# A change to a kernel

A Trainium2 kernel in raw Bass. Each change is traced through the code before it is run; then its result is given, and at the end why.

## The inputs

From the reference program:

~~~python
D_MODEL = 1024
BATCH = 1
SEQ = 256
DEPTH = 2
N_MIXERS = 3
GRID_W = 64
Q_BLOCK = 128
EPS = 1e-6
D_FF = 2816
FFN_RES = 0.5
DIFF_HEAD_DIM = 64
DIFF_HEADS = D_MODEL // (2 * DIFF_HEAD_DIM)
ROPE_THETA = 500000.0
ROPE_DIMS = DIFF_HEAD_DIM // 4
NA_HEAD_DIM = 64
NA_HEADS = D_MODEL // NA_HEAD_DIM
NA_WIN_H = 8
NA_WIN_W = 16
GQA_HEAD_DIM = 64
GQA_Q_HEADS = D_MODEL // GQA_HEAD_DIM
GQA_KV_HEADS = GQA_Q_HEADS // 4
AXIAL_THETA = 10000.0
N_A = len(range(0, DEPTH, N_MIXERS))
N_B = len(range(1, DEPTH, N_MIXERS))
N_C = len(range(2, DEPTH, N_MIXERS))
DEPTH_2 = 1
HEAD_DIM = 64
N_MOBA_HEADS = 8
N_FOX_HEADS = 8
MOBA_WIDTH = N_MOBA_HEADS * HEAD_DIM
FOX_WIDTH = N_FOX_HEADS * HEAD_DIM
MOBA_BLOCK = 256
MOBA_TOPK = 3
Q_CHUNK = 128
ROPE_DIM = HEAD_DIM // 4
D_FF_2 = 11 * D_MODEL // 4
CONV_WIDTH = 3
NORM_EPS = 1e-6
N_BRANCH = 2
NEG_INF = -1e30
IN_SPLITS = (MOBA_WIDTH, MOBA_WIDTH, MOBA_WIDTH, FOX_WIDTH, FOX_WIDTH, FOX_WIDTH, N_FOX_HEADS, N_BRANCH * D_MODEL)
def setup_inputs(seed=0):
    out = dict(first_inputs(seed))
    for name, value in second_inputs(seed + 1).items():
        if name != "x":
            out[name + "_2"] = value
    return out
def setup_inputs(seed=0):
    import zlib
    import numpy as np
    out = dict(_drawn_inputs(seed))
    spreads = {}
    factors = {'attn_norm_g_2': 8.0,
     'b_forget_2': 8.0,
     'b_gate_2': 5.538,
     'moba_q_norm_g_2': 8.0,
     'moba_k_norm_g_2': 8.0,
     'fox_q_norm_g_2': 8.0,
     'fox_k_norm_g_2': 8.0,
     'ffn_norm_g_2': 6.829,
     'ffn_conv_b_2': 8.0}
    for name, (base, spread) in spreads.items():
        noise = np.random.default_rng([zlib.crc32(name.encode()), seed]).standard_normal(out[name].shape)
        drawn = base * np.exp(spread * noise) if base else spread * noise
        out[name] = __import__('jax').numpy.asarray(drawn.astype(out[name].dtype))
    for name, factor in factors.items():
        out[name] = (out[name] * factor).astype(out[name].dtype)
    return out
~~~

## The kernel

This version passes the check below. Parts that the changes do not touch are left out, as marked.

~~~python
from contextlib import ExitStack
import concourse.bass as bass
from concourse import mybir
F32 = mybir.dt.float32
F32R = mybir.dt.float32r
ALU = mybir.AluOpType
ACT = mybir.ActivationFunctionType
AX_X = mybir.AxisListType.X
P = 128
S = 256
NT = S // P
D = 1024
KT = D // P
# ... lines 14 to 19 left out
UP = KT // 2
# ... lines 21 to 24 left out
GR = S // GW
NAH = 16
MASKED = -1e30
TAPS = 3
NAP = 16
SPLIT = (0, 1, 3, 4, 5, 7, 8, 11)
XB = [sum(8 if q in SPLIT else 4 for q in range(r)) for r in range(12)]
C_ID, C_ROPE, C_WIN, C_CAUS, C_TRI, C_FLIP, C_HEAD, C_END = 0, 128, 192, 256, 384, 896, 1024, 1032
B_ATTN, B_FFN, B_SUB, B_CONV, B_END = 0, 8, 16, 17, 17 + 4 * 22
def build(nc, x, norm_g, ffn1_wg, ffn1_wu, ffn1_wd, ffn2_wg, ffn2_wu, ffn2_wd, diff_w_in, diff_w_out,
# ... lines 35 to 37 left out
          ffn_conv_b_2, w_ffn_down_2, const_pack, out):
    ctx = ExitStack()
    with ctx:
        def sb(name, shape, dt=F32):
            return ctx.enter_context(nc.sbuf_tensor(name, shape, dt))
        def sem(name):
            return ctx.enter_context(nc.semaphore(name))
# ... lines 45 to 48 left out
        xhi = sb("xhi", [P, KT, S], F32R)
        xlo = sb("xlo", [P, KT, S], F32R)
        thi = sb("thi", [P, 2, S], F32R)
        tlo = sb("tlo", [P, 2, S], F32R)
        qkv = sb("qkv", [P, NT, 3 * D])
        qT = sb("qT", [P, KT, S])
        kT = sb("kT", [P, KT, S])
        osb = sb("osb", [P, NT, D])
        kT1 = osb[:].rearrange("p t (k s) -> p (t k) s", s=S)
        sqa = sb("sqa", [P, D])
        aux = sb("aux", [P, 8192])
        gpost = sb("gpost", [P, D])
        ex = sb("ex", [P, 3, 2, S])
        aT = sb("aT", [P, 2, 4, P])
        cst = sb("cst", [P, C_END])
        rowsA = sqa[0:96, 0:P]
        rowsB = sqa[0:B_END, P:2 * P]
        o_sb = qkv[:, :, 0:D]
        gA = sb("gA", [P, 96])
        gB = sb("gB", [P, B_END])
        qkg = sb("qkg", [P, 4, HD])
        lamv = sb("lamv", [P, 4, HD])
        lamp = sb("lamp", [P, 2, HD])
        lam = sb("lam", [P, 8])
        nh = sb("nh", [P, 32])
        ssx = sb("ssx", [P, NT])
        rx = sb("rx", [P, NT])
        ssy = sb("ssy", [P, NT, 2])
        ry = sb("ry", [P, NT])
        sso = sb("sso", [P, NT, 32])
        ro = sb("ro", [P, NT, 32])
        nmx = sb("nmx", [P, 2, 2])
        rs = sb("rs", [P, NT, 16])
        ri = sb("ri", [P, NT, 16])
        wf = sb("wf", [P, KT, 8])
        wfx = sb("wfx", [P, KT, 16], F32R)
        bfg = sb("bfg", [P, 8])
        lf = sb("lf", [P, 3, NT, 8])
        lf4 = aux[:, 6144:6144 + NT * P].rearrange("p (t c) -> p t c", t=NT)
        cB = aux[:, 6144 + S:6144 + 2 * S]
        cH = thi[:, 0]
        cL = thi[:, 1]
        cR = [(xhi, xlo)[hd // 4][:, UP + hd % 4] for hd in range(8)]
        wgt = sb("wgt", [P, 2])
        cw = sb("cw", [P, 4, 2])
        ident = cst[:, C_ID:C_ID + P]
        rope = cst[:, C_ROPE:C_ROPE + 64].rearrange("p (t c) -> p t c", t=NT)
        win = cst[:, C_WIN:C_WIN + GW]
        flip = cst[:, C_FLIP:C_FLIP + P]
        caus = cst[:, C_CAUS:C_CAUS + P]
        tri = cst[:, C_TRI:C_TRI + 2 * S].rearrange("p (t c) -> p t c", t=NT)
        silu = qkv[:, 0, 0:512].rearrange("p (t c) -> p t c", t=NT)
        hs = qkv[:, 0, 512:1024].rearrange("p (t c) -> p t c", t=NT)
        ug = qkv[:, 0, 1024:2048].rearrange("p (t c) -> p t c", t=NT)
        cv0 = qkv[:, 1, 0:512].rearrange("p (f c) -> p f c", f=2)
        cv1 = qkv[:, 1, 512:1024].rearrange("p (f c) -> p f c", f=2)
        cv2 = qkv[:, 1, 1024:1536].rearrange("p (f c) -> p f c", f=2)
        nab = aux[:, :].rearrange("p (t h c) -> p t h c", t=NT, h=NAH)
        gates = aux[:, 0:4096].rearrange("p (t c) -> p t c", t=NT)
        bgate = aux[:, 4096:6144]
        head_row = cst[:, C_HEAD:C_HEAD + 8]
        sq4 = [sqa[:]] + [qT[:, 4 * i:4 * i + 4, :].rearrange("p k c -> p (k c)") for i in range(2)] + [sqa[:]]
        thiB, tloB = xhi[:, KT - 2:KT], xlo[:, KT - 2:KT]
        junk = ex[:].rearrange("p a b c -> p (a b c)")[:, 0:D]
        pad = qT[0:120, :, :].rearrange("p k c -> p (k c)")[:, 0:254].rearrange("p (a c) -> p a c", a=2)
        ps = ctx.enter_context(nc.psum_tensor("ps", [P, 8, 512], F32))
        Y, Z = 0, 4
        scratch = nc.dram_tensor("rpb_scratch", (240, 127), F32, kind="Internal").ap()
        s_dma = [sem(f"unit_landed{i}") for i in range(RING)]
        s_hi = sem("hi_done")
        s_lo = sem("lo_done")
        s_used = sem("unit_used")
        s_cst = sem("ident_landed")
        s_cst2 = sem("consts_landed")
        s_rowsB = sem("rowsB_landed")
        s_yt = sem("y_bank_done")
        s_x = [sem(f"x_landed{i}") for i in range(3)]
        s_rows = sem("rows_landed")
        s_nh = sem("half_exponent_set")
        s_gT = sem("gains_transposed")
        s_gev = sem("gains_ready")
        s_gp = sem("post_gain_landed")
        s_src = sem("xt_source_ready")
        s_tr = sem("xt_transposed")
        s_xh = sem("xt_hi")
        s_xl = sem("xt_lo")
        s_ssx = sem("pre_norm_sum")
        s_rx = sem("pre_norm_rstd")
        s_si = sem("silu_done")
        s_hc = sem("hidden_ready")
        s_ht = sem("hidden_transposed")
        s_hth = sem("hidden_hi")
        s_htl = sem("hidden_lo")
        s_ssy = sem("post_norm_sum")
        s_ry = sem("post_norm_rstd")
        s_qa = sem("chunk_evac_act")
        s_qv = sem("chunk_evac_dve")
        s_qr = sem("qkv_ready")
        s_qt = sem("qk_transposed")
        s_qta = sem("qT_ready")
        s_ktv = sem("kT_ready")
        s_kta = sem("kT1_ready")
        s_kz = sem("kT_rest_zero")
        s_sc = sem("scores_done")
        s_mx = sem("max_done")
        s_ex = sem("exp_done")
        s_a = sem("probs_ready")
        s_at = sem("probs_transposed")
        s_ate = sem("probsT_ready")
        s_pv = sem("pv_done")
        s_sq = sem("head_squares")
        s_ss = sem("head_sums")
        s_ro = sem("head_rstd")
        s_v = sem("dve_step")
        s_p = sem("pool_step")
        s_pad = sem("pad_set")
        s_rp = sem("rpb_landed")
        s_scr = sem("scratch_written")
        s_nab = sem("bias_landed")
        s_nar = sem("bias_ready")
        s_lam = sem("lambda_landed")
        s_lsum = sem("lambda_sums")
        s_lexp = sem("lambda_exp")
        s_b2 = sem("block2_small_landed")
        s_aux2 = sem("block2_aux_landed")
        s_wf = sem("forget_weights_landed")
        s_wfh = sem("forget_hi")
        s_wfl = sem("forget_lo")
        s_fz = sem("forget_logits")
        s_fe = sem("forget_act")
        s_fv = sem("forget_dve")
        s_fc = sem("forget_cumsum")
        s_fh = sem("forget_cumsum_hi")
        s_fr = sem("forget_terms_ready")
        s_one = sem("forget_ones_set")
        s_fcv = sem("forget_rows_ready")
        s_sub = sem("sublayer_gain_ready")
        s_g = sem("gate_logits")
        s_sg = sem("gates_ready")
        s_cw = sem("conv_taps")
        s_ug = sem("up_copied")
        s_ut = sem("up_transposed")
        s_c0 = sem("conv_tap2")
        s_c1 = sem("conv_tap1")
        s_cc = sem("conv_hidden")
        s_t1 = sem("conv_tap1_half")
        s_si2 = sem("conv_silu")
        s_out = sem("out_written")
        block = ctx.enter_context(nc.Block())
        def bank(b, t=0, w=2):
            return ps[:, b:b + w, :].rearrange("p b c -> p (b c)")
        def used(n0):
            return RING + n0 + 1
# ... lines 202 to 208 left out
        def hi(act, n0, it=0):
# ... lines 210 to 214 left out
            nc.scalar.copy(whi[:, s], raw[:, s]).then_inc(s_hi, 1)
        def lo(dve, n0, it=0):
# ... lines 217 to 258 left out
        def turn_half(pe, r, t, b):
# ... lines 260 to 265 left out
            for k in range(4):
                ins = nc.tensor.transpose(turned(t, 4 * b + k), h[:, t, (4 * b + k) * P:(4 * b + k + 1) * P], ident)
# ... lines 268 to 304 left out
        def col_unit(pe, n0, it, j, banks):
            s = slot(n0)
            pe.wait_ge(s_lo, RING + n0 + 1 + RING * it)
            for i in range(2):
                k = 2 * j + i
                last = mm3([ps[:, b] for b in banks], xhi[:, k], xlo[:, k], s, i, k == 0, k == KT - 1)
            last.then_inc(s_used, 1)
        def row_unit(pe, n0, it, ahi, alo, base, start, stop, between=None):
# ... lines 313 to 341 left out
        def keep_warm(pe, count, out_):
            for _ in range(count):
                nc.tensor.matmul(out_, ident, ident, start=True, stop=True)
        def turn_out(pe, r, src, half, base, step, reverse=False):
            for t in range(NT):
                pe.wait_ge(s_src, 4 * (r - 1) + 2 * half + t + 1)
                for k in range(UP):
                    o = ps[:, base + step * t, k * P:(k + 1) * P]
                    a = src[:, t, (UP * half + k) * P:(UP * half + k + 1) * P]
                    ins = nc.tensor.matmul(o, a, flip, start=True, stop=True) if reverse else nc.tensor.transpose(o, a, ident)
# ... lines 352 to 383 left out
        def gainA(layer, j):
            return lambda k: gA[:, (layer * 6 + j) * KT + k:(layer * 6 + j) * KT + k + 1]
# ... lines 386 to 486 left out
        def gate_up(pe, n0, it, units=range(UP)):
# ... lines 488 to 526 left out
        def ffn_pe(pe, f, n0, r, nr, mid=None):
            b = NCH * f
            def hidden_t(c):
                pe.wait_ge(s_hc, 2 * b + 2 * c + 2)
                for j in range(2):
                    for t in range(NT):
                        ins = nc.tensor.transpose(ps[:, Z + 2 + j, t * P:(t + 1) * P],
                                                  hs[:, t, j * P:(j + 1) * P], ident)
                ins.then_inc(s_ht, 1)
            ffn_pe_with(pe, f, n0, r, hidden_t, nr=nr, mid=mid)
        def ffn_act(act, f, n0, r):
# ... lines 538 to 543 left out
            def hidden(c, j):
                if j == 0:
                    act.wait_ge(s_ht, b + c + 1)
                if isinstance(c, int) and c == LAST:
                    nc.scalar.copy(thiB[:, j], ps[:, Z + 2 + j, 0:S]).then_inc(s_hth, 1)
                    return
                rows_used(act, n0, c, j)
                nc.scalar.copy(thi[:, j], ps[:, Z + 2 + j, 0:S]).then_inc(s_hth, 1)
# ... lines 552 to 609 left out
        def proj_sp(sp, n0, w, cols=(0, 1)):
            part_sp(sp, n0, w, cols)
            for j in range(UP, KT):
# ... lines 613 to 664 left out
        def qk_turn(pe, m, kind, which):
            for bk in range(4):
                if which == 1:
                    pe.wait_ge(s_qta, 4 * m + bk + 1)
                for p in (2 * bk, 2 * bk + 1):
                    c0 = qk_cols(kind, p)[which]
                    for t in range(NT):
# ... lines 672 to 675 left out
                        else:
                            ins = nc.tensor.transpose(o, a, ident)
# ... lines 678 to 683 left out
        def kT_act(act, m):
            for bk in range(4):
                act.wait_ge(s_qt, 8 * m + 4 + bk + 1)
                nc.scalar.copy(kT1[HD:P, 2 * bk:2 * bk + 2, :].rearrange("p k c -> p (k c)"),
# ... lines 688 to 695 left out
        def attn_pe(pe, m, kind, between):
# ... lines 697 to 721 left out
            def turn(i):
# ... lines 723 to 732 left out
                for c in range(1 if kind == "diff" else 2):
                    for st in range(keys(kind, t)):
                        ins = nc.tensor.transpose(ps[:, Y + 1 + 2 * (i % 2), (2 * c + st) * P:(2 * c + st + 1) * P],
                                                  ex[:, i % NEX, c, st * P:(st + 1) * P], ident)
# ... lines 737 to 761 left out
        def attn_act(act, m, kind, between):
# ... lines 763 to 773 left out
            for i in range(NTASK + 2):
                between(i)
                if i >= 2:
# ... lines 777 to 784 left out
                    nc.scalar.copy(dst[:, 0:n, 0:k], src[:, 0:n, 0:k]).then_inc(s_ate, 1)
# ... lines 786 to 800 left out
        def attn_dve(dve, steps, m, kind, between):
# ... lines 802 to 827 left out
            for i in range(NTASK + 1):
                between(i)
                if i in (6, 7) and kind == "b2":
# ... lines 831 to 833 left out
                    nc.vector.tensor_tensor((xhi, xlo)[i - 6][:, UP:KT], cB.unsqueeze(1).broadcast_to([P, 4, S]),
# ... lines 835 to 895 left out
        def conv_ffn_pe(pe):
            n0 = n["f4"]
            def turn(c):
                pe.wait_ge(s_ug, 2 * c + 2)
                for g in range(2):
                    for j in range(2):
                        for t in range(NT):
                            ins = nc.tensor.transpose(ps[:, Z + 2 + g, j * S + t * P:j * S + (t + 1) * P],
                                                      ug[:, t, g * FC + j * P:g * FC + (j + 1) * P], ident)
                ins.then_inc(s_ut, 1)
            ffn_pe_with(pe, 4, n0, 11, turn, early=True)
        def conv_ffn_act(act):
# ... lines 908 to 921 left out
            def hidden(c, j):
                act.wait_ge(s_cc, 2 * c + j + 1)
                rows_used(act, n0, c, j)
                nc.scalar.copy(thi[:, j], cv2[:, j]).then_inc(s_hth, 1)
# ... lines 926 to 960 left out
                    dve.wait_ge(s_si2, 2 * c + j + 1)
                    nc.vector.tensor_tensor(cv2[:, j], cv1[:, j], ps[:, Z + 2, j * S:(j + 1) * S], ALU.mult).then_inc(s_cc, 1)
            def hidden(c, j):
                dve.wait_ge(s_hth, 2 * b + 2 * c + j + 1)
                nc.vector.tensor_tensor(tlo[:, j], cv2[:, j], thi[:, j].bitcast(F32), ALU.subtract).then_inc(s_htl, 1)
            for j in range(4):
                lo(dve, n0 + RING + j)
            conv(0)
            hidden(0, 0)
            hidden(0, 1)
            def body(it):
                for j in range(4):
                    lo(dve, n0 + RING + 4 + j, it)
                conv(it + 1)
                for j in range(2):
                    hidden(it + 1, j)
                    lo(dve, n0 + RING + 8 + j, it)
            chunks(dve, n0, body)
            add_dve(dve, 8, n0 + 65)
        n = {}
        at = 0
        for name, count in (("f0", 66), ("qkv0", 24), ("out0", 8), ("f1", 66), ("f2", 66), ("qkv1", 24), ("out1", 8),
                            ("f3", 66), ("qkv2", 24), ("gates", 16), ("bra", 4), ("brb", 4), ("out2", 8), ("f4", 66)):
            n[name] = at
            at += count
        N_UNITS = at
        ffn_w = [(ffn1_wg[0], ffn1_wu[0], ffn1_wd[0]), (ffn2_wg[0], ffn2_wu[0], ffn2_wd[0]),
                 (ffn1_wg[1], ffn1_wu[1], ffn1_wd[1]), (ffn2_wg[1], ffn2_wu[1], ffn2_wd[1])]
        POST = [(0, 1), (0, 3), (0, 5), (1, 1), (1, 3), (1, 5)]
        POST_SRC = [4 * r for r in (1, 3, 4, 5, 7, 8)]
        FINAL_SRC = 4 * 12
        def post_gain(sp, q):
            if q >= 1:
                sp.wait_ge(s_src, POST_SRC[q - 1])
            i, j = POST[q]
            sp.dma_start(gpost[:], norm_g[i, j:j + 1, :].broadcast_to([P, D])).then_inc(s_gp, 16)
        @block.sync
        def _(sp):
            sp.dma_start(cst[:, 0:P], const_pack[:, 0:P]).then_inc(s_cst, 16)
            sp.dma_start(h[:, 0, 0:512], x[0, 0:P, 0:512]).then_inc(s_x[0], 16)
            def load_x(j):
                if j == 0:
                    sp.dma_start(h[:, 0, 512:D], x[0, 0:P, 512:D]).then_inc(s_x[1], 16)
                if j == 3:
                    sp.dma_start(h[:, 1], x[0, P:S, :]).then_inc(s_x[2], 16)
            ffn_sp(sp, n["f0"], *ffn_w[0], 0, load_x)
            chunk_sp(sp, n["qkv0"], diff_w_in[0], [512 * c for c in range(6)])
            post_gain(sp, 1)
            proj_sp(sp, n["out0"], diff_w_out[0])
            ffn_sp(sp, n["f1"], *ffn_w[1], 2)
            ffn_sp(sp, n["f2"], *ffn_w[2], 3)
            chunk_sp(sp, n["qkv1"], na_w_in[0], [512 * c for c in range(6)])
            post_gain(sp, 4)
            proj_sp(sp, n["out1"], na_w_out[0])
            ffn_sp(sp, n["f3"], *ffn_w[3], 5)
            chunk_sp(sp, n["qkv2"], w_in_2[0], [512 * c for c in B2_ORDER])
            chunk_sp(sp, n["gates"], w_in_2[0], [3080 + 512 * c for c in range(4)])
            part_sp(sp, n["bra"], w_branch_moba_2[0])
            part_sp(sp, n["brb"], w_branch_fox_2[0])
            proj_sp(sp, n["out2"], w_out_2[0], (1, 0))
            up = w_ffn_up_2[0]
            ffn_sp(sp, n["f4"], up[:, 0:F], up[:, F:2 * F], w_ffn_down_2[0])
            for idx in range(4):
                t, c = idx // 2, slice((idx % 2) * 512, (idx % 2 + 1) * 512)
                sp.wait_ge(s_src, FINAL_SRC - 3 + idx)
                sp.dma_start(out[0, t * P:(t + 1) * P, c], h[:, t, c]).then_inc(s_out, 16)
            sp.wait_ge(s_out, 64)
        @block.gpsimd
        def _(pool):
            steps = Steps(pool, s_p)
            pool.dma_start(rowsB[B_ATTN:B_ATTN + 8], attn_norm_g_2.rearrange("a (k c) -> (a k) c", c=P)).then_inc(s_rowsB, 16)
            pool.dma_start(rowsB[B_FFN:B_FFN + 8], ffn_norm_g_2.rearrange("a (k c) -> (a k) c", c=P)).then_inc(s_rowsB, 16)
# ... lines 1033 to 1042 stand in the diff
            pool.wait_ge(s_rp, 16)
            pool.dma_start(scratch.rearrange("(p a) c -> p a c", a=2), pad).then_inc(s_scr, 16)
            pool.wait_ge(s_scr, 16)
            for r in range(GR):
                t, half = r // 2, r % 2
                for kr in range(GR):
                    src = bass.AP(scratch.tensor, (7 - r + kr) * 127, [[1, GW], [15 * 127, NAH], [1, GW]])
                    dst = nab[half * GW:(half + 1) * GW, t, :, kr * GW:(kr + 1) * GW]
                    if kr % 2 == 0:
                        pool.wait_ge(s_ht, (r * GR + kr) // 2 + 1)
                    pool.dma_start(dst, src).then_inc(s_nab, 16)
            pool.dma_start(lamv[:].rearrange("p a c -> p (a c)"), diff_lambda.rearrange("a b c -> a (b c)").broadcast_to([P, 4 * HD])).then_inc(s_lam, 16)
            for i, g in enumerate((moba_q_norm_g_2, moba_k_norm_g_2, fox_q_norm_g_2, fox_k_norm_g_2)):
                pool.dma_start(qkg[:, i], g.broadcast_to([P, HD])).then_inc(s_b2, 16)
            pool.dma_start(bfg[:], b_forget_2.broadcast_to([P, 8])).then_inc(s_b2, 16)
            pool.dma_start(wf[:], w_in_2[0, :, 3072:3080].rearrange("(k p) c -> p k c", p=P)).then_inc(s_wf, 16)
            post_pool(pool, steps, 0, 0.5)
            pre_pool(pool, steps, 1)
            zero_pool(pool, 0, 1)
            for g in range(4):
                pool.wait_ge(s_ss, g + 1)
                c = slice(4 * (g // 2), 4 * (g // 2) + 4)
                rstd(steps, ro[:, g % 2, c], sso[:, g % 2, c], P).then_inc(s_ro, 1)
            post_pool(pool, steps, 1, 1.0)
            pre_pool(pool, steps, 2)
            pool.wait_ge(s_nab, 16 * GR * GR)
            pool.wait_ge(s_cst2, 16)
            for i in range(NAP):
                t, rows = i // (NAP // NT), NAH * GR * NT // NAP
                pool.wait_ge(s_used, used(n["f1"] + 3 * i))
                v = nab[:, t].rearrange("p h (r c) -> p (h r) c", r=GR)[:, rows * (i % (NAP // NT)):rows * (i % (NAP // NT) + 1)]
                nc.gpsimd.tensor_tensor(v, v, win.unsqueeze(1).broadcast_to([P, rows, GW]), ALU.add).then_inc(s_nar, 1)
            post_pool(pool, steps, 2, 0.5)
            pre_pool(pool, steps, 3)
            post_pool(pool, steps, 3, 0.5)
            pre_pool(pool, steps, 4)
            zero_pool(pool, 1, 4)
            post_pool(pool, steps, 4, 1.0)
            pre_pool(pool, steps, 5)
            post_pool(pool, steps, 5, 0.5)
            pool.dma_start(bgate, b_gate_2.rearrange("a b c -> a (b c)").broadcast_to([P, 2 * D])).then_inc(s_aux2, 16)
            pre_pool(pool, steps, 6)
            zero_pool(pool, 2, 6)
            nc.gpsimd.memset(lf4, 0.0).then_inc(s_one, 1)
            pool.wait_ge(s_one, 1)
            nc.gpsimd.memset(cL[HD:P].bitcast(F32), 1.0).then_inc(s_one, 1)
            pool.wait_ge(s_one, 2)
            nc.gpsimd.memset(cB[0:HD], 1.0).then_inc(s_one, 1)
            pool.wait_ge(s_one, 3)
            for t in range(NT):
                pool.wait_ge(s_ss, 4 + 2 * (t + 1))
                rstd(steps, ro[:, t], sso[:, t], HD).then_inc(s_ro, 1)
# ... lines 1095 to 1103 stand in the diff
            hi(act, 1)
            split_act(act, 0, gainA(0, 0), 0, 1)
            hi(act, 2)
            hi(act, 3)
# ... lines 1108 to 1113 stand in the diff
            hi(act, 4)
            for t in range(NT):
                pre_act(act, 0, t)
            hi(act, 5)
            ffn_act(act, 0, n["f0"], 0)
            post_act(act, 0, 1, n["f0"] + 65, 0.5, 1, gainA(0, 2), 1)
            def qkv_act(m, n0, r):
                for e in range(5):
                    tops_act(act, n0 + UP * e)
                    evac_act(act, m, n0, e, r, IN_ORDER)
                if m == 0:
                    act.wait_ge(s_scr, 16)
                qT_act(act, m)
                tops_act(act, n0 + UP * 5, range(1))
                kT_act(act, m)
                def between(i):
                    if i == 10:
                        evac_act(act, m, n0, 5, r, IN_ORDER)
                    if i in (2, 6, 10):
                        hi(act, n0 + UP * 5 + RING + 1 + i // 4)
                    if i == (16 if m == 0 else 14):
                        if m == 0:
                            act.wait_ge(s_sub, 1)
                        out_act(act, r + 1 if m == 0 else 6, 0, Y, 2, gain_sub if m == 0 else 1.0)
                return between
            act.wait_ge(s_lsum, 1)
            nc.scalar.activation(lam[:, 2:4], lam[:, 0:2], ACT.Exp).then_inc(s_lexp, 1)
            attn_act(act, 0, "diff", qkv_act(0, n["qkv0"], 1))
            for j in range(2):
                hi(act, n["out0"] + RING + j)
            out_act(act, 2, 1, Z, 1, gain_sub)
            for j in range(2, 5):
                hi(act, n["out0"] + RING + j)
            post_act(act, 1, 2, n["out0"] + 7, 1.0, 3, gainA(0, 4), 2)
            ffn_act(act, 1, n["f1"], 2)
            post_act(act, 2, 3, n["f1"] + 65, 0.5, 4, gainA(1, 0), 3)
            ffn_act(act, 2, n["f2"], 3)
            post_act(act, 3, 4, n["f2"] + 65, 0.5, 5, gainA(1, 2), 4)
            attn_act(act, 1, "na", qkv_act(1, n["qkv1"], 4))
            for j in range(2):
                hi(act, n["out1"] + RING + j)
            out_act(act, 6, 1, Z, 1)
            for j in range(2, 5):
                hi(act, n["out1"] + RING + j)
            post_act(act, 4, 5, n["out1"] + 7, 1.0, 7, gainA(1, 4), 5)
            ffn_act(act, 3, n["f3"], 5)
            post_act(act, 5, 6, n["f3"] + 65, 0.5, 8, gainB(B_ATTN), 6)
            n0, ng = n["qkv2"], n["gates"]
            act.wait_ge(s_wf, 16)
            nc.scalar.copy(wfx[:, :, 0:8], wf[:]).then_inc(s_wfh, 1)
            for e in range(4):
                tops_act(act, n0 + UP * e)
                evac_act(act, 2, n0, e, 6, B2_ORDER)
            act.wait_ge(s_qa, 16)
            act.wait_ge(s_qv, 16)
            for k in range(4):
                if k == 3:
                    act.wait_ge(s_ss, 5)
                nc.scalar.activation(sq4[k], qkv[:, k // 2, (k % 2) * 1536:(k % 2) * 1536 + D],
                                     ACT.Square).then_inc(s_sq, 1)
            tops_act(act, n0 + UP * 4)
            evac_act(act, 2, n0, 4, 6, B2_ORDER)
            tops_act(act, n0 + UP * 5)
            evac_act(act, 2, n0, 5, 6, B2_ORDER)
            act.wait_ge(s_fv, 2)
            nc.scalar.activation(lf[:, 1], lf[:, 1], ACT.Exp, scale=-1.0).then_inc(s_fe, 1)
            act.wait_ge(s_fe, 1)
            nc.scalar.activation(lf[:, 1], lf[:, 1], ACT.Ln, bias=1.0).then_inc(s_fe, 1)
            tops_act(act, ng)
            act.wait_ge(s_fc, 1)
            nc.scalar.copy(cH, ps[:, Y, 0:S]).then_inc(s_fh, 1)
            tops_act(act, ng + UP)
            qT_act(act, 2)
            tops_act(act, ng + 2 * UP, range(2))
            kT_act(act, 2)
            tops_act(act, ng + 2 * UP, range(2, UP))
            tops_act(act, ng + 3 * UP, range(1))
            nb, no = n["bra"] + RING, n["out2"] + RING
            def between_act(i):
                if i in (2, 3, 5):
                    hi(act, ng + 3 * UP + RING + (i + 1) // 2)
                if i == 14:
                    out_act(act, 9, 0, Y, 2)
                if i == 17:
                    hi(act, nb)
            def sigmoid(g):
                nc.scalar.activation(gates[:, :, g * D:(g + 1) * D], gates[:, :, g * D:(g + 1) * D],
                                     ACT.Sigmoid).then_inc(s_sg, 1)
            attn_act(act, 2, "b2", between_act)
            act.wait_ge(s_g, 8)
            sigmoid(0)
            hi(act, nb + 1)
            out_act(act, 9, 1, Z, 1)
            hi(act, nb + 2)
            hi(act, nb + 3)
            sigmoid(1)
            hi(act, nb + 4)
            hi(act, nb + 5)
            out_act(act, 10, 0, Y, 2)
            hi(act, nb + 6)
            hi(act, nb + 7)
            hi(act, no)
            out_act(act, 10, 1, Z + 2, 1)
            for j in range(1, 6):
                hi(act, no + j)
            split_act(act, 11, gainB(B_FFN), 0, 0)
            next_act(act, 11, gainB(B_FFN), 7, n["out2"] + 7)
            conv_ffn_act(act)
        @block.vector
        def _(dve):
            steps = Steps(dve, s_v)
            dve.sem_inc(s_lo, RING)
            dve.wait_ge(s_gev, 1)
            lo(dve, 0)
            split_dve(dve, 0, gainA(0, 0), 0, 0)
            lo(dve, 1)
            split_dve(dve, 0, gainA(0, 0), 0, 1)
            lo(dve, 2)
            lo(dve, 3)
            for b in range(2):
# ... lines 1234 to 1241 stand in the diff
            def qkv_dve(m, n0, r, rotate):
                for e in range(4):
                    tops_dve(dve, n0 + UP * e)
                    evac_dve(dve, m, n0, e, r, IN_ORDER)
                if rotate:
                    dve.wait_ge(s_qa, 6 * m + 4)
                    dve.wait_ge(s_qv, 6 * m + 4)
                    dve.wait_ge(s_scr, 16)
                    rope_dve(dve, steps, 0, 32)
                tops_dve(dve, n0 + UP * 4)
                evac_dve(dve, m, n0, 4, r, IN_ORDER)
                tops_dve(dve, n0 + UP * 5, range(1))
                kT_dve(dve, m)
                def between(i):
                    if i == 10:
                        evac_dve(dve, m, n0, 5, r, IN_ORDER)
                    if i in (3, 7, 11):
                        lo(dve, n0 + UP * 5 + RING + (i + 1) // 4)
                    if i == (17 if m == 0 else 15):
                        out_dve(dve, r + 1 if m == 0 else 6, 0, Y, 2, gain_sub if m == 0 else 1.0)
                return between
            dve.wait_ge(s_lam, 16)
            steps.done(nc.vector.tensor_tensor(lamp[:], lamv[:].rearrange("p (a b) c -> p a b c", b=2)[:, :, 0],
                                               lamv[:].rearrange("p (a b) c -> p a b c", b=2)[:, :, 1], ALU.mult))
            nc.vector.tensor_reduce(lam[:, 0:2], lamp[:], AX_X, ALU.add).then_inc(s_lsum, 1)
            dve.wait_ge(s_lexp, 1)
            steps.done(nc.vector.tensor_tensor(lam[:, 5:6], lam[:, 3:4], lam[:, 2:3], ALU.subtract))
            steps.done(nc.vector.tensor_scalar(lam[:, 4:5], lam[:, 5:6], -LAM_INIT, None, ALU.add))
# ... lines 1270 to 1275 stand in the diff
            for j in range(1, 5):
                lo(dve, n["out0"] + RING + j)
            post_dve(dve, steps, 1, n["out0"] + 7, 3, gainA(0, 4))
            dve.wait_ge(s_rx, 3)
            ffn_dve(dve, 1, n["f1"])
            post_dve(dve, steps, 2, n["f1"] + 65, 4, gainA(1, 0))
            dve.wait_ge(s_rx, 4)
            ffn_dve(dve, 2, n["f2"])
            post_dve(dve, steps, 3, n["f2"] + 65, 5, gainA(1, 2))
            between = qkv_dve(1, n["qkv1"], 4, False)
            dve.wait_ge(s_nar, NAP)
            attn_dve(dve, steps, 1, "na", between)
            lo(dve, n["out1"] + RING)
            out_dve(dve, 6, 1, Z, 1)
            for j in range(1, 5):
                lo(dve, n["out1"] + RING + j)
            post_dve(dve, steps, 4, n["out1"] + 7, 7, gainA(1, 4))
            dve.wait_ge(s_rx, 6)
            ffn_dve(dve, 3, n["f3"])
            post_dve(dve, steps, 5, n["f3"] + 65, 8, gainB(B_ATTN))
            n0, ng = n["qkv2"], n["gates"]
            dve.wait_ge(s_wfh, 1)
            nc.vector.tensor_tensor(wfx[:, :, 8:16], wf[:], wfx[:, :, 0:8].bitcast(F32), ALU.subtract).then_inc(s_wfl, 1)
            for e in range(4):
                tops_dve(dve, n0 + UP * e)
                evac_dve(dve, 2, n0, e, 6, B2_ORDER)
            def head_scale(t):
                dve.wait_ge(s_ro, 4 + t + 1)
                for half in range(2):
                    v = qkv[:, t, half * 1536:half * 1536 + D].rearrange("p (g c) -> p g c", c=HD)
                    steps.done(nc.vector.tensor_tensor(
                        v, v, ro[:, t, half * 16:(half + 1) * 16].unsqueeze(2).broadcast_to([P, 16, HD]), ALU.mult))
                    for w in range(2):
                        vv = v[:, 8 * w:8 * w + 8]
                        steps.done(nc.vector.tensor_tensor(
                            vv, vv, qkg[:, 2 * half + w].unsqueeze(1).broadcast_to([P, 8, HD]), ALU.mult))
            def gate_logits(c):
                dve.wait_ge(s_used, used(ng + UP * c + 3))
                for t in range(NT):
                    nc.vector.scalar_tensor_tensor(out=gates[:, t, c * 512:(c + 1) * 512],
                                                   in0=ps[:, Z + 2 * (c % 2) + t], scalar=rx[:, t:t + 1],
                                                   in1=bgate[:, c * 512:(c + 1) * 512], op0=ALU.mult,
                                                   op1=ALU.add).then_inc(s_g, 1)
            for k in range(4):
                dve.wait_ge(s_sq, 4 + k + 1)
                nc.vector.tensor_reduce(sso[:, k // 2, (k % 2) * 16:(k % 2 + 1) * 16],
                                        sq4[k].rearrange("p (g c) -> p g c", c=HD), AX_X, ALU.add).then_inc(s_ss, 1)
            tops_dve(dve, n0 + UP * 4)
            evac_dve(dve, 2, n0, 4, 6, B2_ORDER)
            dve.wait_ge(s_b2, 80)
            head_scale(0)
            tops_dve(dve, n0 + UP * 5)
            evac_dve(dve, 2, n0, 5, 6, B2_ORDER)
            dve.wait_ge(s_fz, 2)
            steps.done(nc.vector.tensor_reduce(lf[:, 1], ps[:, Y, 0:32].rearrange("p (t w c) -> p t c w", t=NT, w=2),
                                               AX_X, ALU.add))
            for t in range(NT):
                steps.done(nc.vector.scalar_tensor_tensor(out=lf[:, 0, t], in0=lf[:, 1, t],
                                                          scalar=rx[:, t:t + 1], in1=bfg[:], op0=ALU.mult, op1=ALU.add))
            nc.vector.tensor_scalar(lf[:, 2], lf[:, 0], 0.0, None, ALU.min).then_inc(s_fv, 1)
            dve.wait_ge(s_fv, 1)
            nc.vector.scalar_tensor_tensor(out=lf[:, 1], in0=lf[:, 2], scalar=-2.0, in1=lf[:, 0],
                                           op0=ALU.mult, op1=ALU.add).then_inc(s_fv, 1)
            head_scale(1)
            dve.wait_ge(s_fe, 2)
            dve.wait_ge(s_one, 3)
            nc.vector.tensor_tensor(lf4.rearrange("p t (g c) -> p t g c", g=4)[:, :, :, 0:8],
                                    lf[:, 2].unsqueeze(2).broadcast_to([P, NT, 4, 8]),
                                    lf[:, 1].unsqueeze(2).broadcast_to([P, NT, 4, 8]), ALU.subtract).then_inc(s_fv, 1)
            tops_dve(dve, ng)
            dve.wait_ge(s_aux2, 16)
            gate_logits(0)
            rope_dve(dve, steps, 0, 16)
            dve.wait_ge(s_fh, 1)
            steps.done(nc.vector.tensor_copy(cL[0:32], cH[0:32].bitcast(F32)))
            steps.done(nc.vector.tensor_tensor(cL[32:64], ps[32:64, Y, 0:S], cH[32:64].bitcast(F32), ALU.subtract))
            steps.done(nc.vector.tensor_scalar(cB[64:96], cH[64:96].bitcast(F32), -1.0, None, ALU.mult))
            nc.vector.tensor_tensor(cB[96:128], cH[96:128].bitcast(F32), ps[96:128, Y, 0:S], ALU.subtract).then_inc(s_fcv, 1)
            tops_dve(dve, ng + UP)
            gate_logits(1)
            tops_dve(dve, ng + 2 * UP, range(2))
            kT_dve(dve, 2)
            tops_dve(dve, ng + 2 * UP, range(2, 3))
            gate_logits(2)
            tops_dve(dve, ng + 2 * UP, range(3, UP))
            nb = n["bra"] + RING
            def between_dve(i):
                if i in (1, 3, 4, 9):
                    lo(dve, ng + 3 * UP + RING + (1, 3, 4, 9).index(i))
                if i == 5:
                    gate_logits(3)
                if i == 15:
                    out_dve(dve, 9, 0, Y, 2)
            def merged(half):
                for t in range(NT):
                    idx, c = 2 * half + t, slice(half * 512, (half + 1) * 512)
                    dve.wait_ge(s_used, used(n["brb"] + 2 * half + 1))
                    if idx >= 2:
                        dve.wait_ge(s_src, 36 + idx - 1)
                    steps.done(nc.vector.tensor_tensor(sqa[:, t * 512:(t + 1) * 512], gates[:, t, D + c.start:D + c.stop],
                                                       ps[:, (Z if half else Z + 2) + t], ALU.mult))
                    nc.vector.tensor_tensor(osb[:, t, c], osb[:, t, c], sqa[:, t * 512:(t + 1) * 512], ALU.add).then_inc(s_src, 1)
            attn_dve(dve, steps, 2, "b2", between_dve)
            lo(dve, nb)
            out_dve(dve, 9, 1, Z, 1)
            lo(dve, nb + 1)
            dve.wait_ge(s_used, used(n["bra"] + 3))
            dve.wait_ge(s_sg, 1)
            for t in range(NT):
                steps.done(nc.vector.tensor_tensor(osb[:, t], gates[:, t, 0:D], bank(Y + 2 * t), ALU.mult))
            lo(dve, nb + 2)
            lo(dve, nb + 3)
            dve.wait_ge(s_sg, 2)
            merged(0)
            lo(dve, nb + 4)
            out_dve(dve, 10, 0, Y, 2)
            lo(dve, nb + 5)
            merged(1)
            lo(dve, nb + 6)
            out_dve(dve, 10, 1, Z + 2, 1)
            lo(dve, nb + 7)
            for j in range(6):
                lo(dve, n["out2"] + RING + j)
            add_dve(dve, 7, n["out2"] + 7)
            split_dve(dve, 11, gainB(B_FFN), 0, 0)
            next_dve(dve, 11, gainB(B_FFN), n["out2"] + 7)
            conv_ffn_dve(dve, steps)
        @block.tensor
        def _(pe):
            pe.sem_inc(s_used, RING)
# ... lines 1406 to 1414 stand in the diff
            ffn_pe(pe, 0, n["f0"], 0, 1, turn_rows)
            def qkv_pe(m, n0, r, kind):
                first_chunk(pe, n0, r)
                for e in range(1, 5):
                    chunk_pe(pe, m, n0, e, range(UP))
                if kind == "diff":
                    pe.wait_ge(s_qr, 1)
                    pe.wait_ge(s_cst2, 16)
                pe.wait_ge(s_qa, 6 * m + 4)
                pe.wait_ge(s_qv, 6 * m + 4)
                qk_turn(pe, m, kind, 0)
                chunk_pe(pe, m, n0, 5, range(1))
                qk_turn(pe, m, kind, 1)
                no, xr = n0 + 24, r + 1
                def between(i):
                    if i == 1:
                        chunk_pe(pe, m, n0, 5, range(1, 2))
                    if i in (3, 5, 7, 9):
                        last_chunk_half(pe, n0 + UP * 5 + (i + 1) // 4 + 1, (i + 1) // 4 + 1, (i - 3) // 2 % 2)
                    if kind == "diff":
                        if i == 15:
                            turn_out(pe, xr, o_sb, 0, Y, 2)
                        if i == 18:
                            part_unit(pe, no, xr, 0, 0, (Y, Y + 2))
                    else:
                        if i == 13:
                            turn_out(pe, xr, o_sb, 0, Y, 2, True)
                        if i in (16, 17):
                            part_unit(pe, no, xr, 0, 0, (Y, Y + 2), (i - 16,))
                        if i == 18:
                            part_unit(pe, no, xr, 1, 0, (Y, Y + 2))
                return between
            def last_chunk_half(pe, n0, j, i):
                s = slot(n0)
                pe.wait_ge(s_lo, RING + n0 + 1)
                last = mm3([ps[:, Z + 2], ps[:, Z + 3]], xhi[:, 2 * j + i], xlo[:, 2 * j + i], s, i, False, j == UP - 1 and i == 1)
                if i == 1:
                    last.then_inc(s_used, 1)
            attn_pe(pe, 0, "diff", qkv_pe(0, n["qkv0"], 1, "diff"))
            part_unit(pe, n["out0"], 2, 1, 0, (Y, Y + 2))
            part_unit(pe, n["out0"], 2, 2, 0, (Y + 1, Y + 3))
            turn_out(pe, 2, o_sb, 1, Z, 1)
            part_unit(pe, n["out0"], 2, 3, 0, (Y + 1, Y + 3))
            end_rows(pe, n["out0"], 2, 3)
            ffn_pe(pe, 1, n["f1"], 3, 4)
            ffn_pe(pe, 2, n["f2"], 4, 5)
            attn_pe(pe, 1, "na", qkv_pe(1, n["qkv1"], 5, "na"))
            part_unit(pe, n["out1"], 6, 2, 0, (Y + 1, Y + 3))
            turn_out(pe, 6, o_sb, 1, Z, 1, True)
            part_unit(pe, n["out1"], 6, 3, 0, (Y + 1, Y + 3))
            end_rows(pe, n["out1"], 6, 7)
            ffn_pe(pe, 3, n["f3"], 7, 8)
            n0, ng = n["qkv2"], n["gates"]
            def gate_pe(c, units):
                if c < 2:
                    pe.wait_ge(s_qa, 17 + c)
                    pe.wait_ge(s_qv, 17 + c)
                else:
                    pe.wait_ge(s_g, 2 * (c - 1))
                for j in units:
                    col_unit(pe, ng + UP * c + j, 0, j, [Z + 2 * (c % 2), Z + 2 * (c % 2) + 1])
            def forget_logits(t):
                c = slice(t * P, (t + 1) * P)
                o = ps[:, Y, t * 16:t * 16 + 16]
                for k in range(KT):
                    nc.tensor.matmul(o, xhi[:, k, c], wfx[:, k], start=k == 0, stop=False)
                    ins = nc.tensor.matmul(o, xlo[:, k, c], wfx[:, k], start=False, stop=k == KT - 1)
                ins.then_inc(s_fz, 1)
            first_chunk(pe, n0, 8)
            for e in range(1, 4):
                chunk_pe(pe, 2, n0, e, range(UP))
            pe.wait_ge(s_wfl, 1)
# ... lines 1487 to 1550 left out
_INS = ['x', 'norm_g', 'ffn1_wg', 'ffn1_wu', 'ffn1_wd', 'ffn2_wg', 'ffn2_wu', 'ffn2_wd', 'diff_w_in', 'diff_w_out',
# ... lines 1552 to 1556 left out
def kernel(**inputs):
# ... lines 1558 to 1564 left out
    given.append(("const_pack", constants()))
# ... lines 1566 to 1575 left out
~~~

## The check

Each version is built for the chip and then run in the instruction-level simulator with its race detector on. The run must end, and the outputs must be finite and agree with the reference within bounds. A version can fail by a data race, a semaphore race, a deadlock, NaN or inf, wrong values, a read of memory that it has not written, or a refusal by the build. The simulator fills memory that was never written with NaN and refuses most reads of bytes that still belong to an earlier tile.

## Change 1, to the kernel above

~~~diff
--- before.py
+++ after.py
@@ -1033,10 +1033,10 @@
             pool.dma_start(rowsB[B_SUB:B_SUB + 1], diff_subln).then_inc(s_rowsB, 16)
             pool.dma_start(rowsB[B_CONV:B_CONV + 66], ffn_conv_w_2.rearrange("a j (k c) -> (a j k) c", c=P)).then_inc(s_rowsB, 16)
             pool.dma_start(rowsB[B_CONV + 66:B_CONV + 88], ffn_conv_b_2.rearrange("a (k c) -> (a k) c", c=P)).then_inc(s_rowsB, 16)
-            pool.dma_start(cst[:, P:], const_pack[:, P:]).then_inc(s_cst2, 16)
             nc.gpsimd.memset(nh[:], -0.5).then_inc(s_nh, 1)
             pool.wait_ge(s_nh, 1)
             pre_pool(pool, steps, 0)
+            pool.dma_start(cst[:, P:], const_pack[:, P:]).then_inc(s_cst2, 16)
             nc.gpsimd.memset(pad, MASKED).then_inc(s_pad, 1)
             pool.wait_ge(s_pad, 1)
             pool.dma_start(pad[:, :, 48:79], na_rpb[0].rearrange("h d c -> (h d) c").rearrange("(p a) c -> p a c", a=2)).then_inc(s_rp, 16)
@@ -1095,9 +1095,11 @@
             pre_pool(pool, steps, 7)
         @block.scalar
         def _(act):
-            act.dma_start(rowsA, norm_g.rearrange("i j (k c) -> (i j k) c", c=P)).then_inc(s_rows, 16)
+            rows = norm_g.rearrange("i j (k c) -> (i j k) c", c=P)
+            act.dma_start(rowsA[0:KT], rows[0:KT]).then_inc(s_rows, 16)
+            act.dma_start(rowsA[KT:], rows[KT:]).then_inc(s_rows, 16)
             act.wait_ge(s_gT, 1)
-            nc.scalar.copy(gA[:], ps[:, Y + 2, 0:96]).then_inc(s_gev, 1)
+            nc.scalar.copy(gA[:, 0:KT], ps[:, Y + 2, 0:KT]).then_inc(s_gev, 1)
             act.wait_ge(s_gev, 1)
             split_act(act, 0, gainA(0, 0), 0, 0)
             hi(act, 0)
@@ -1108,6 +1110,7 @@
             split_act(act, 0, gainA(0, 0), 1, 0)
             split_act(act, 0, gainA(0, 0), 1, 1)
             act.wait_ge(s_gT, 2)
+            nc.scalar.copy(gA[:, KT:], ps[:, Y + 2, KT:96])
             nc.scalar.copy(gB[:], ps[:, Y + 2, P:P + B_END]).then_inc(s_gev, 1)
             for s in s_x:
                 act.wait_ge(s, 16)
@@ -1234,8 +1237,7 @@
                 split_dve(dve, 0, gainA(0, 0), 1, b)
             for i in range(4, RING):
                 lo(dve, i)
-            dve.wait_ge(s_cst, 16)
-            dve.wait_ge(s_cst2, 16)
+            dve.wait_ge(s_gev, 2)
             dve.wait_ge(s_rx, 1)
             ffn_dve(dve, 0, n["f0"])
             post_dve(dve, steps, 0, n["f0"] + 65, 1, gainA(0, 2))
@@ -1270,6 +1272,7 @@
             dve.wait_ge(s_gev, 2)
             nc.vector.tensor_scalar(gB[:, B_SUB:B_SUB + 1], gB[:, B_SUB:B_SUB + 1], 1.0 - LAM_INIT, None,
                                     ALU.mult).then_inc(s_sub, 1)
+            dve.wait_ge(s_cst2, 16)
             attn_dve(dve, steps, 0, "diff", qkv_dve(0, n["qkv0"], 1, True))
             lo(dve, n["out0"] + RING)
             out_dve(dve, 2, 1, Z, 1, gain_sub)
@@ -1406,9 +1409,11 @@
             pe.wait_ge(s_cst, 16)
             keep_warm(pe, 5, ps[:, Y + 3, 0:P])
             pe.wait_ge(s_rows, 16)
-            nc.tensor.transpose(ps[:, Y + 2, 0:96], rowsA, ident[0:96, 0:96]).then_inc(s_gT, 1)
+            nc.tensor.transpose(ps[:, Y + 2, 0:KT], rowsA[0:KT], ident[0:KT, 0:KT]).then_inc(s_gT, 1)
             def turn_rows():
                 pe.wait_ge(s_rowsB, 80)
+                pe.wait_ge(s_rows, 32)
+                nc.tensor.transpose(ps[:, Y + 2, 0:96], rowsA, ident[0:96, 0:96])
                 nc.tensor.transpose(ps[:, Y + 2, P:P + B_END], rowsB, ident[0:B_END, 0:B_END]).then_inc(s_gT, 1)
             turn_half(pe, 0, 0, 0)
             keep_warm(pe, 8, ps[:, Y + 3, 0:P])
~~~

### Trace

1. The hunks, in order.
   - Pool: the `cst[:, P:]` load (`s_cst2`, +16) moves from before the `nh` memset to after `pre_pool(pool, steps, 0)`.
   - ACT, start: one `rowsA` load becomes two, rows 0:8 and 8:96, each +16 on `s_rows`. The first `gA` copy shrinks to columns 0:8 of bank `Y + 2`.
   - ACT, later: a copy of `gA[:, 8:96]` is added after `act.wait_ge(s_gT, 2)`, before the `gB` copy that carries `s_gev`.
   - DVE, before `ffn_dve(dve, 0, ...)`: waits on `s_cst` and `s_cst2` go, and `s_gev` >= 2 comes in.
   - DVE, before the diff attention: `dve.wait_ge(s_cst2, 16)` is added.
   - PE: the first transpose covers `rowsA[0:8]` only. `turn_rows` waits `s_rows` >= 32 and transposes all 96 rows before `rowsB`.

2. Pool load. It writes `cst` columns 128 to 1031. Readers in print: `win` on Pool after `pool.wait_ge(s_cst2, 16)`, `flip` on PE in `turn_out` for "na", behind the `pe.wait_ge(s_cst2, 16)` in `qkv_pe` for "diff", and the rope and masks on DVE. Could Pool block in `pre_pool` for ever before issuing it? `pre_pool(0)` stood before the pad memset already, and it depends on squares from ACT. ACT reaches `pre_act(act, 0, t)` after `s_gT` >= 2. That needs `turn_rows`, which waits `s_rowsB` 80 and `s_rows` 32, and PE's earlier wait on `s_cst`, none of which needs `s_cst2`. The five `rowsB` loads are issued before the memset. No cycle appears in these lines.

3. DVE removed waits. Does anything between the old place and the new one read `cst[:, P:]`? The printed stretch is `ffn_dve(0)`, `post_dve(0)`, the lambda steps and the `gB` scale. The lambda steps read `lamv`, `lamp` and `lam`; the scale reads `gB`. The FFN body is left out in part, but its hidden transposes use `ident` on PE, which waits `s_cst` 16. The first rope read is in `qkv_dve`'s call, `between = qkv_dve(...)` being evaluated as an argument of `attn_dve`. That call is traced after the new wait statement, so the new wait stands ahead of `rope_dve`. Closed for the printed lines.

4. The split `gA`. The first use is `split_act(act, 0, gainA(0, 0), 0, 0)`. `gainA(0, 0)` gives columns k to k+1 for k in 0..7, so only 0:8 are read, and that is exactly what the short copy writes. DVE uses the same gain after `s_gev` >= 1. `gainA(0, 2)` starts at column 16 and is first used in `post_act`/`post_dve` of round 1. DVE now waits `s_gev` >= 2 before its FFN. The increment sits on the `gB` copy, one ACT instruction after the `gA[:, 8:96]` copy. The Trainium skill's PSUM page calls the ScalarE queue strict FIFO, and the later copy's completion is the signal. Is ACT's own later read of `gA[:, 16:]` covered? It lies after the whole `ffn_act(act, 0, ...)`, whose waits on DVE work come after DVE's `s_gev` >= 2. Closed.

5. Bank `Y + 2` and the second transpose. It rewrites columns 0:96, including 0:8 that ACT copied. Could PE write 0:8 while ACT is still reading? `turn_rows` is handed to `ffn_pe` as `mid`, and FFN matmuls before it depend on weight and x splits made on ACT after `act.wait_ge(s_gev, 1)`. So the first copy has completed. The `rowsB` transpose goes to columns 128 up, with no accumulation group involved. ACT reads after `s_gT` >= 2, raised by the later of the two transposes; the TensorE page states that matmuls complete in program order. Shapes: `rowsA[0:8]` is [8, 128], identity [8, 8], output [128, 8]; legal. `rowsA` lies in `sqa`, and ACT's squares into it come after `s_gT` >= 2, hence after the second transpose.

6. The `s_rows` semaphore. Lines:
   `act.dma_start(rowsA[0:KT], rows[0:KT]).then_inc(s_rows, 16)`
   `act.dma_start(rowsA[KT:], rows[KT:]).then_inc(s_rows, 16)`
   then on PE `pe.wait_ge(s_rows, 16)` followed by the transpose of `rowsA[0:KT]`.
   No wait separates the two loads: ACT issues both, then stops at `act.wait_ge(s_gT, 1)`. Both are in flight together. Can the value 16 be reached with the first load unfinished?
   - By the Trainium skill's DMA page, a DMA's 16 is a sum of single increments from the k engines it uses, and an HWDGE sequencer writes the remaining 16 − k at once.
   - The first load has an outer dimension of 8 rows, so k = 8: the semaphore gets 8 at once and 8 as data lands. The second load has 88 rows; the largest k up to 16 dividing 88 is 11, so 5 come at once and 11 on landing.
   - At issue of both the value is already 8 + 5 = 13. Three completions from engines of the second load give 16, while none of the first load's eight engines need have landed.
   The same page names this case: two DMAs in flight sharing one semaphore let a partial wait pass early, and completion is not FIFO per issuing engine. So the wait at 16 can be met by different increments.

7. Does another line order the first load before the PE transpose? Before it PE waits `s_cst` 16, which belongs to the SP load of `ident`; that says nothing of `rowsA`. `keep_warm(pe, 5, ...)` is only time. The ordering therefore rests wholly on `s_rows` >= 16.
   Compare the other shared semaphores: `s_rowsB` has five loads and a single wait at 80, `s_b2` five and 80, `s_out` four and 64, `s_nab` waited at its full total. The x loads each have their own `s_x[i]`. `s_gp` is shared, but after its first use `post_gain` waits `s_src` before issuing. A partial wait over loads in flight occurs newly at `s_rows`. The later wait at 32 is the full total and is sound.

8. Weighing. The data movement, the gain columns, the moved constants and the bank reuse close in the printed lines. The remaining fault is the wait at `s_rows` 16, present on every schedule as an unordered pair of increments, and standing almost at PE's start, ahead of anything else. Its consequence could be a stale read of `rowsA[0:8]`, but the ambiguity of the semaphore itself is met first. The forecast is a semaphore race at `pe.wait_ge(s_rows, 16)`.

Verdict before the run: it fails with a semaphore race (chance of passing: 8 in 100).

### Result

The version failed with a semaphore race.

~~~text
SemaphoreRace: PE (I-4545) waits for semaphore $116 rows_landed >= 16, which can be met by Activation (I-1148) (incremented it to 16) and also by Activation (I-1149) (incremented it to 32): on hardware the wait may pass after either.
~~~

## Trying a fix

Step 6 found this fault. The message's $116 is `s_rows`; Activation I-1148 and I-1149 are the loads of `rowsA[0:KT]` and `rowsA[KT:]`, and PE I-4545 waits for 16. The second load needs its own semaphore, which keeps both loads in flight and the early transpose.

~~~diff
--- before.py
+++ after.py
@@ -125,4 +125,5 @@
         s_x = [sem(f"x_landed{i}") for i in range(3)]
         s_rows = sem("rows_landed")
+        s_rows2 = sem("rows_rest_landed")
         s_nh = sem("half_exponent_set")
         s_gT = sem("gains_transposed")
@@ -1098,5 +1099,5 @@
             rows = norm_g.rearrange("i j (k c) -> (i j k) c", c=P)
             act.dma_start(rowsA[0:KT], rows[0:KT]).then_inc(s_rows, 16)
-            act.dma_start(rowsA[KT:], rows[KT:]).then_inc(s_rows, 16)
+            act.dma_start(rowsA[KT:], rows[KT:]).then_inc(s_rows2, 16)
             act.wait_ge(s_gT, 1)
             nc.scalar.copy(gA[:, 0:KT], ps[:, Y + 2, 0:KT]).then_inc(s_gev, 1)
@@ -1413,5 +1414,5 @@
             def turn_rows():
                 pe.wait_ge(s_rowsB, 80)
-                pe.wait_ge(s_rows, 32)
+                pe.wait_ge(s_rows2, 16)
                 nc.tensor.transpose(ps[:, Y + 2, 0:96], rowsA, ident[0:96, 0:96])
                 nc.tensor.transpose(ps[:, Y + 2, P:P + B_END], rowsB, ident[0:B_END, 0:B_END]).then_inc(s_gT, 1)
~~~

Each semaphore now has one load and one wait at its full 16, so neither wait can be met by the other load. PE has passed the `s_rows` wait before `turn_rows`, so all 96 rows are covered. One semaphore is added to a count that should still fit. The main risk is a hidden second fault: the `gA[:, KT:]` copy carries no increment and relies on the later `gB` copy. ScalarE's in-order queue makes that unlikely to fail. Chance of passing: 86 in 100.

The patched version passed the check.

The run confirms that `s_rows2` removes the semaphore race and that the whole program then passes; it was not run on a chip. The patch cures the fault and gives up nothing: both loads stay in flight and the early transpose of `rowsA[0:KT]` stays. The copy of `gA[:, KT:]` without its own increment passed as part of the whole, which no run tested alone. The printed lines show no other place to mend.

## Why change 1 failed

The deciding rule is in the Trainium skill's DMA page: where two DMAs in flight share a semaphore, a wait for less than their total can pass on increments of either. Before the change one load fed `s_rows`, so 16 was the full total.

A chip could be harmed (not run): stale rows would enter `gA[:, 0:KT]`, and the later copy renews only `gA[:, KT:]`.

The trace in hindsight. The forecast was right. Step 6 decided it, and its numbers recount correctly. Step 7 rightly sets the case apart from `s_rowsB`, `s_b2`, `s_out` and `s_nab`, which are waited at their full totals.

Steps 2, 3, 4 and 5 rest partly on left-out lines: the bodies of `pre_pool`, `pre_act`, the FFN helpers and `split_act`, and the place where `mid` runs. The patched version keeps the moved `cst` load, the split `gA` copy and the second transpose, so its pass settles those doubts for the simulator only. The run showed no second fault.

To carry over. When one DMA is split in two so that a consumer can start on the first part, check whether both parts still increment one semaphore while a wait asks for less than their total with both in flight.
